# Pooling and gated attention block followed by modulated attention and MLP block

A Trainium2 kernel in raw Bass, and a series of changes to it. Each change is traced through the code, then its result is given.

The kernel streams weight units from `wall` through a three-slot `raw` ring, splits each unit except the "ada" ones into a high and a low F32R part on ScalarE and VectorE, and multiplies with three matmuls per product through `three`. Each engine has a `Lane` that records instructions together with the semaphore counts they must wait for, and `run` replays them as `wait_ge` and `then_inc`. While a projection accumulates, `fill` pops attention work from `queue`, `flush` steps the generators in `pend`, and `pump` runs weight splits and "ada" pieces from `bg`. Eight PSUM banks are shared, in part through `Ring` objects, and the `free` tokens of each `Bank` order the next writer after the last reader. SBUF buffers are reused by closing one `ExitStack` and opening another, and the new writers wait for tokens of the old readers.

## The inputs

The reference program's inputs, by name, type and shape:

~~~text
x: float32 [1, 512, 1024]
meta_tokens: float32 [16, 1024]
norm_g: float32 [1, 1024]
w_in: float32 [1, 1024, 5128]
b_forget: float32 [1, 8]
pool_w: float32 [1, 4, 128, 128]
pool_scale: float32 [1, 512]
w_up_pool: float32 [1, 512, 1024]
w_up_attn: float32 [1, 512, 1024]
w_out: float32 [1, 1024, 1024]
final_norm_g: float32 [1024]
c_2: float32 [1, 1024]
g_norm1_2: float32 [1, 1024]
w_in_2: float32 [1, 1024, 3072]
g_q_2: float32 [1, 64]
g_k_2: float32 [1, 64]
rel_bias_2: float32 [1, 8, 257]
w_o_2: float32 [1, 1024, 1024]
g_norm2_2: float32 [1, 1024]
w1_2: float32 [1, 1024, 4096]
w2_2: float32 [1, 4096, 1024]
w_ada_2: float32 [1, 1024, 6144]
b_ada_2: float32 [1, 6144]
~~~

## The kernel

This version passes the check below. Parts that the changes do not touch are left out, as marked.

~~~python
from contextlib import ExitStack
import concourse.bass as bass
from concourse import mybir
F32 = mybir.dt.float32
F32R = mybir.dt.float32r
ALU = mybir.AluOpType
ACT = mybir.ActivationFunctionType
AX = mybir.AxisListType
D = 1024
SEQ = 512
META = 16
TOK = META + SEQ
UNIT = 2048
RATE_CA, RATE_SB, RATE_WO = 1.5, 2, 2.5
NEG = -1.0e30
EPS = 1e-6
C_U, C_ZP, C_Q, C_K, C_V, C_ZA, C_F, C_GP, C_GA = 0, 512, 1024, 1536, 2048, 2560, 3072, 3080, 4104
ORDER_1 = (("qk", 0), ("qk", 1), ("uz", 0), ("qk", 2), ("uz", 1), ("qk", 3), ("uz", 2), ("uz", 3))
def plan():
    ada = [("ada", "w_ada_2", kt, g) for g in range(3) for kt in range(8)]
    out = [("rows", "w_in", kh, C_V) for kh in range(2)]
    out += [("cols", "w_in", C_ZA + 256 * j, C_ZA + 256 * j + 128) for j in range(2)]
    for kind, p in ORDER_1:
        out.append(("cols", "w_in", (C_Q if kind == "qk" else C_U) + 128 * p, (C_K if kind == "qk" else C_ZP) + 128 * p))
    for e in range(4):
        n = (1, 2, 2) if e == 3 else (2, 1, 2)
        for i, d in enumerate((2 * e, 2 * e + 1)):
            out.append(("cols", "w_in", C_GP + 128 * d, C_GA + 128 * d))
            out += [ada.pop(0) for _ in range(n[i])]
        out.append(("up", "", e, 0))
        out += [ada.pop(0) for _ in range(n[2])]
    for ch in range(2):
        for kh in range(2):
            out.append(("rows", "w_out", kh, 512 * ch))
            out.append(ada.pop(0))
    out += [("rows", "w_in_2", kh, 2560) for kh in range(2)]
    for p in range(4):
        out.append(("cols", "w_in_2", 1536 + 128 * p, 2048 + 128 * p))
    out += [("rows", "w_in_2", kh, 1024) for kh in range(2)]
    for p in range(4):
        out.append(("cols", "w_in_2", 128 * p, 512 + 128 * p))
    for ch in range(2):
        for kh in (1, 0):
            out.append(("rows", "w_o_2", kh, 512 * ch))
    for q in range(4):
        for j in range(4):
            out.append(("cols", "w1_2", 1024 * q + 256 * j, 1024 * q + 256 * j + 128))
        for ch in range(2):
            for kh in range(2):
                out.append(("rows", "w2_2", 2 * q + kh, 512 * ch))
    assert not ada
    return out
class Sig:
    def __init__(self, sem, step):
        self.sem, self.step, self.n = sem, step, 0
    def now(self):
        return (self, self.n)
class Lane:
    def __init__(self):
        self.ops, self.seen = [], {}
    def __call__(self, method, *args, w=(), s=None, **kw):
        need = {}
        stack = [w]
        while stack:
            one = stack.pop()
            if one is None:
                continue
            if isinstance(one, tuple) and len(one) == 2 and isinstance(one[0], Sig):
                if self.seen.get(one[0], 0) < one[1]:
                    self.seen[one[0]] = need[one[0]] = one[1]
            else:
                stack.extend(one)
        self.ops.append((list(need.items()), method, args, kw, s))
        if s is None:
            return None
        s.n += s.step
        return s.now()
    def run(self, eng):
        for need, method, args, kw, s in self.ops:
            for sig, v in need:
                eng.wait_ge(sig.sem, v)
            ins = method(*args, **kw)
            if s is not None:
                ins.then_inc(s.sem, s.step)
class Bank:
    def __init__(self, ap):
        self.ap, self.free, self.busy = ap, [], False
    def freed(self, *tokens):
        self.free, self.busy = list(tokens), False
class Ring:
    def __init__(self, banks, flush):
        self.banks, self.n, self.flush = banks, 0, flush
    def next(self):
        self.n += 1
        b = self.banks[(self.n - 1) % len(self.banks)]
        while b.busy:
            self.flush()
        return b
def program(nc, x, meta, wall, wf, poolw, params, fng, bada, rel, out):
    units = plan()
    crows = nc.dram_tensor("c_rows", (8, TOK), F32, kind="Internal").ap()
    kept = nc.dram_tensor("x_kept", (4, 128, D), F32, kind="Internal").ap()
    A, V, G, T, SY = nc.scalar, nc.vector, nc.gpsimd, nc.tensor, nc.sync
    with ExitStack() as ctx:
        def sb(name, shape, dt=F32, where=ctx):
            return where.enter_context(nc.sbuf_tensor(name, shape, dt))
        sigs = {}
        def S(name, step=1):
            if name not in sigs:
                sigs[name] = Sig(ctx.enter_context(nc.semaphore("s_" + name)), step)
            return sigs[name]
        def DS(name):
            return S(name, 16)
        pe, act, dve, pool, sp = Lane(), Lane(), Lane(), Lane(), Lane()
        psum = ctx.enter_context(nc.psum_tensor("psum", [128, 8, 512], F32))
        banks = [Bank(psum[:, i, :]) for i in range(8)]
        NR, NH = 3, 2
# ... lines 118 to 121 left out
        hl = sb("hl", [128, 8, TOK], F32R)
        ah = sb("ah", [128, 8, SEQ], F32R)
        al = sb("al", [128, 8, SEQ], F32R)
        ident = sb("ident", [128, 128])
        ones = sb("ones", [128, TOK])
        blk = sb("blk", [128, 128])
        eps = sb("eps", [128, 1])
        mis = sb("mis", [128, 2112])
        gt = sb("gt", [128, 2, D])
        sgt = sb("sgt", [128, 2056])
        two = sb("two", [128, 2, SEQ])
        tmp = sb("tmp", [128, 2, SEQ])
        cols = sb("cols", [128, 4, 8])
        prm = sb("prm", [128, 39])
        cact = sb("cact", [128, 8])
        half = sb("half", [128, 16])
        sm = sb("sm", [128, 512])
        ccol = sb("ccol", [128, 4, 8])
        acc = mis[:, 0:2048]
        c_ng, c_ps, c_g1, c_g2, c_c, c_gqk, c_bf = (prm[:, 0:8], prm[:, 8:12], prm[:, 12:20], prm[:, 20:28],
                                                    prm[:, 28:36], prm[:, 36:38], prm[:, 38:39])
        pool(G.memset, ones[:, :], 1.0, s=S("p_const"))
        pool(G.memset, half[:, :], -0.5, s=S("p_const"))
        pool(G.memset, eps[:, :], EPS, s=S("p_const"))
        t = pool(G.memset, ident[:, :], 0.0, s=S("p_const"))
        pool(G.affine_select, out=ident[:, :], in_=ident[:, :], compare_op=ALU.not_equal, fill=1.0, base=0,
             pattern=[[-1, 128]], channel_multiplier=1, w=t, s=S("p_const"))
        t = pool(G.memset, blk[:, :], 0.0, s=S("p_const"))
        pool(G.memset, blk[0:64, 0:64], 1.0, w=t, s=S("p_const"))
        t_const = pool(G.memset, blk[64:128, 64:128], 1.0, w=t, s=S("p_const"))
        st = {"dma": 0, "split": 0, "w": 0, "use": 0, "rate": 0, "due": 0, "ring": None,
              "last": sum(u[0] != "ada" for u in units) - 1}
        bg = []
        landed, slot_free, parts_of, done, ada = {}, {}, {}, {}, {"free": None}
        def load():
            n = st["dma"]
            if n < len(units):
                st["dma"] += 1
                landed[n] = sp(SY.dma_start, raw[:, n % NR, :], wall[n], w=slot_free.get(n - NR),
                               s=DS(f"d_w{n % NR}"))
        def ada_unit(n):
            _, _, kt, g = units[n]
            def clear():
                ada_finish()
                t0 = pool(G.memset, acc, 0.0, w=ada["free"], s=S("p_acc"))
                ada["t"] = [sp(SY.dma_start, acc[0:1, :], bada[g:g + 1, :], w=t0, s=DS("d_bada"))] * 4
            def piece(i):
                def run():
                    c = slice(512 * i, 512 * i + 512)
                    ada["t"][i] = dve(V.scalar_tensor_tensor, acc[:, c], raw[:, n % NR, c], cact[:, kt:kt + 1],
                                      acc[:, c], ALU.mult, ALU.add, w=[landed[n], ada["t"][i], t_cact],
                                      s=S("v_acc"))
                    if i == 3:
                        slot_free[n] = ada["t"][3]
                        load()
                        if kt == 7:
                            ada["ready"] = (g, ada["t"][3])
                return run
            if kt == 0:
                bg.append(clear)
            bg.extend(piece(i) for i in range(4))
        def split_next():
            while st["split"] < len(units) and units[st["split"]][0] == "ada":
                st["split"] += 1
                ada_unit(st["split"] - 1)
            n = st["split"]
            if n >= len(units):
                return
            st["split"] += 1
# ... lines 191 to 193 left out
            def piece(j):
                c = slice(512 * j, 512 * j + 512)
                r = raw[:, n % NR, c]
                def upper():
                    parts.append([act(A.activation, wh[:, i, c], r, ACT.Copy, w=[landed[n], done.get(w - NH)],
                                      s=S("a_wh"))])
                def lower():
                    t = parts[j]
                    t.append(dve(V.tensor_tensor, wl[:, i, c], r, wh[:, i, c].bitcast(F32), ALU.subtract,
                                 w=[t[0], done.get(w - NH)], s=S("v_wl")))
                    if j == 3:
                        slot_free[n] = list(t)
                        load()
# ... lines 207 to 210 left out
        def ada_finish():
            if "ready" not in ada:
                return
            ring = st["ring"]
            g, tk = ada.pop("ready")
            ends = []
            for hf in range(2):
# ... lines 218 to 227 left out
                else:
# ... lines 229 to 240 left out
                    b.free = [t2]
                ends.append(t)
                mod_tok[which] = t2
            ada["free"] = ends
        queue, pend = [], []
        def flush():
            for g in list(pend):
                if next(g, True):
                    pend.remove(g)
        def rotating(bk):
            return Ring(bk, flush)
        def begin(g):
            next(g)
            pend.append(g)
        def settle():
            while pend:
                flush()
        def pump(left):
            for _ in range(-(-len(bg) // max(left, 1))):
                bg.pop(0)()
        def fill(n):
            st["due"] += n
            while st["due"] >= 1:
                st["due"] -= 1
                if queue:
                    queue.pop(0)()
        def drain():
            while queue:
                queue.pop(0)()
            settle()
        class Parts:
            def __init__(self, w):
                self.parts = parts_of[w]
            def __getitem__(self, j):
                while len(self.parts) <= j or len(self.parts[j]) < 2:
                    bg.pop(0)()
                return self.parts[j]
        class Unit:
            def __init__(self):
                w = self.w = st["use"]
                st["use"] += 1
                self.h, self.l = wh[:, w % NH, :], wl[:, w % NH, :]
                while st["w"] <= min(w + 1, st["last"]):
                    split_next()
                self.t, self.left = Parts(w), 8
            def slot(self):
                if self.left:
                    pump(self.left)
                    self.left -= 1
                if self.left == 4:
                    ada_finish()
            def over(self, t):
                done[self.w] = t
                pump(1)
        def three(bank, lh, ll, rh, rl, first, last, w=None, s=None):
            pe(T.matmul, bank, lh, rh, start=first, stop=False, skip_group_check=True, w=w)
            pe(T.matmul, bank, lh, rl, start=False, stop=False, skip_group_check=True)
            return pe(T.matmul, bank, ll, rh, start=False, stop=last, skip_group_check=True, s=s)
        def group_cols(u, bank, src, src_tok, sub=0, base=None, nk=8, c0=0, n=SEQ, k0=0):
            for k in range(nk):
                o = (k * 256 + sub * 128) if base is None else base + 128 * k
                t = three(bank.ap[:, 0:n], u.h[:, o:o + 128], u.l[:, o:o + 128], src[0][:, k0 + k, c0:c0 + n],
                          src[1][:, k0 + k, c0:c0 + n], k == 0, k == nk - 1,
                          w=[src_tok[k0 + k], u.t[o // 512], bank.free if k == 0 else None],
                          s=S("t_mm") if k == nk - 1 else None)
                if n == SEQ:
                    if k % 2:
                        u.slot()
                    fill(st["rate"])
            return t
        def group_rows(src, src_tok, tiles, bank_of, evac, khs=(0, 1), before=None, mid=None):
            for kh in khs:
                if mid and kh == khs[1]:
                    mid()
                u = Unit()
                outer = before is not None and kh == khs[0]
                n = len(tiles)
                for i, k in ([(i, k) for k in range(4) for i in range(n)] if outer
                             else [(i, k) for i in range(n) for k in range(4)]):
                    c0, b = tiles[i], bank_of[i]
                    kk = 4 * kh + k
                    if before and i == 0:
                        before(kk)
                    t = three(b.ap, src[0][:, kk, c0:c0 + 128], src[1][:, kk, c0:c0 + 128],
                              u.h[:, 512 * k:512 * k + 512], u.l[:, 512 * k:512 * k + 512],
                              kh == khs[0] and k == 0, kh == khs[1] and k == 3,
                              w=[src_tok[kk], u.t[k], b.free if kh == khs[0] and k == 0 else None],
                              s=S("t_mm") if k == 3 else None)
                    if k % 2:
                        u.slot()
                    if k == 3 and kh == khs[1]:
                        evac(i, b, t)
                    fill(st["rate"])
                u.over(t)
            return t
        def split_sb(hi, lo, src, w):
            t1 = act(A.activation, hi, src, ACT.Copy, w=w, s=S("a_hi"))
            return [t1, dve(V.tensor_tensor, lo, src, hi.bitcast(F32), ALU.subtract, w=[t1, w], s=S("v_lo"))]
        def rstd(w, i, n, inv, rows=128):
            v = sm[0:rows, i:i + n]
            t = pool(G.tensor_scalar, v, v, inv, EPS, ALU.mult, ALU.add, w=w, s=S("p_ms"))
            return pool(G.tensor_tensor, v, v, half[0:rows, 0:n], ALU.pow, w=[t, t_const], s=S("p_rstd"))
        def square_sum(src, i, w, rows=128):
            j = tmp[0:rows, :, :].rearrange("p a b -> p (a b)")
            return act(A.activation, j, src, ACT.Square, accum_out=sm[0:rows, i:i + 1],
                       w=[w, S("a_sq").now(), S("v_tmp").now()], s=S("a_sq"))
        def transposed(tiles, ring, take):
            toks = {}
            def one(kt):
                b = ring.next()
                for i, (src, tk) in enumerate(tiles):
                    t = pe(T.transpose, b.ap[:, 128 * i:128 * i + 128], src[:, 128 * kt:128 * kt + 128],
                           ident[:, :], w=[tk, t_const, b.free if i == 0 else None],
                           s=S("t_tp") if i == len(tiles) - 1 else None)
                toks[kt] = take(kt, b, t)
            def ahead(kt):
                while len(toks) < min(8, kt + 4):
                    one(len(toks))
            return toks, ahead
# ... lines 360 to 390 left out
        def take_first(kt, b, t):
            g, o = c_ng[:, kt:kt + 1], hh[:, kt, META:TOK]
            t1 = act(A.activation, o, b.ap, ACT.Copy, scale=g, w=t, s=S("a_hi"))
            t2 = dve(V.scalar_tensor_tensor, hl[:, kt, META:TOK], b.ap, g, o.bitcast(F32), ALU.mult,
                     ALU.subtract, w=[t1, t], s=S("v_lo"))
            b.free = [t1, t2]
            return [t1, t2, t_hm]
# ... lines 398 to 401 left out
        class Att:
# ... lines 403 to 415 left out
            def score(self, h, i):
# ... lines 417 to 425 left out
                P = self.p[:, h % 2, self.off[i]:self.off[i] + m + n]
# ... lines 427 to 560 left out
        def do_score(att, h, i):
            def run():
                flush()
                begin(att.score(h, i))
            return run
        def do_turn(att, h, j):
            def run():
                flush()
                while any(4 * h + i not in att.tok for i in range(max(j, 0), 4)):
                    flush()
                begin(att.turn(h, j))
            return run
        def do_value():
            def run():
                flush()
                att, h, j = lag.pop(0)
                while j not in att.ptt:
                    flush()
                att.value(h, j)
            return run
        def push_head(att, h):
            scores = [do_score(att, h, i) for i in (3, 2, 1, 0)] if att else []
            if last_head:
                a, ph = last_head.pop()
                for j in [3, 2, 1, 0] + ([-1] if a.m else []):
                    queue.append(do_turn(a, ph, j))
                    queue.append(lambda x=(a, ph, j): lag.append(x) or (len(lag) > 2 and do_value()()))
                    if scores:
                        queue.append(scores.pop(0))
            queue.extend(scores)
            if att:
                last_head.append((att, h))
            else:
                queue.extend([lambda: lag and do_value()()] * 2)
        def push_pair(att, p):
            push_head(att, 2 * p)
            push_head(att, 2 * p + 1)
        def scored(att, p):
            while p >= 0 and any(4 * h + i not in att.begun for h in (2 * p, 2 * p + 1) for i in range(4)):
                queue.pop(0)()
        def value_parts(att, rows_of):
            def evac(i, b, t):
                r = rows_of[i]
                src = b.ap[0:r, :].rearrange("p (h c) -> p h c", h=8)
                hi, lo = att.v2[0:r, i, :, 0:64], att.v2[0:r, i, :, 64:128]
                t1 = act(A.activation, hi, src, ACT.Copy, w=[t, att.vfree()], s=S("a_hi"))
                t2 = dve(V.tensor_tensor, lo, src, hi.bitcast(F32), ALU.subtract, w=[t1, t, att.vfree()],
                         s=S("v_lo"))
                b.free = [t1, t2]
                att.vtok = [t1, t2]
            return evac
        ub, us, pw = mis[:, 0:528], (mis[:, 528:1056], mis[:, 1056:1584]), mis[:, 1584:2096]
        za = gt.rearrange("p a b -> p (a b)").rearrange("p (a b) -> p a b", a=4)
        zp = two
        t_pw = act(A.dma_start, pw, poolw, s=DS("d_pw"))
        first.close()
        b1 = ExitStack()
        v2 = sb("v2", [128, 5, 8, 128], F32R, where=b1)
        p_sb = sb("p_sb", [128, 2, 4 * META + 1280], where=b1)
        pth = sb("pth", [128, 1280 + SEQ], F32R, where=b1)
        ptl = sb("ptl", [128, 1280 + SEQ], F32R, where=b1)
        q_sb = sb("q_sb", [128, 2, SEQ], where=b1)
        k_sb = sb("k_sb", [128, 2, TOK], where=b1)
        cb = sb("cb", [128, 2, TOK], where=b1)
        tring = rotating([banks[3], banks[6]])
        fg = Att("fg", META, v2, p_sb, (pth, ptl), tring, rotating([banks[2], banks[7]]), rotating([banks[4], banks[5]]), 4)
        fg.vfree = lambda: S("t_tp").now()
        def row_of_c(h):
            i = h % 2
            fg.extra[h] = (cb[:, i, :], sp(SY.dma_start, cb[:, i, :], crows[h:h + 1, :].to_broadcast([128, TOK]),
                                           w=[t_crow, first_over, fg.used.get(h - 2)], s=DS(f"d_cb{i}")))
        fg.prepare = row_of_c
        group_rows(hs, h_tok, [META, META + 128, META + 256, META + 384, 0], banks[0:4] + [banks[7]],
                   value_parts(fg, [128, 128, 128, 128, META]), before=ahead)
        pr = rotating(banks[0:2])
        t = act(A.activation, sm[:, 300:308], c_c, ACT.Sigmoid, w=t_small, s=S("a_c"))
        t_cact = dve(V.tensor_tensor, cact[:, :], c_c, sm[:, 300:308], ALU.mult, w=[t, t_small], s=S("v_c"))
        fb, fmb = banks[5], banks[6]
        for (b, c0, n) in ((fmb, 0, META), (fb, META, SEQ)):
            for k in range(8):
                t = three(b.ap[:, 0:n], wfh[:, k, :], wfl[:, k, :], hh[:, k, c0:c0 + n], hl[:, k, c0:c0 + n],
                          k == 0, k == 7, w=[tw, h_tok[k], b.free], s=S("t_mm") if k == 7 else None)
        dve(V.tensor_scalar, fa[:, 0:META], fmb.ap[:, 0:META], c_bf, None, ALU.add, w=[t, t_small], s=S("v_f"))
        ta = dve(V.tensor_scalar, fa[:, META:TOK], fb.ap, c_bf, None, ALU.add, w=t, s=S("v_f"))
        fb.free, fmb.free = [ta], [ta]
        tb = act(A.activation, fe[:, :], fa[:, :], ACT.Abs, w=ta, s=S("a_f"))
        tb = act(A.activation, fe[:, :], fe[:, :], ACT.Exp, scale=-1.0, w=tb, s=S("a_f"))
        tb = act(A.activation, fe[:, :], fe[:, :], ACT.Ln, bias=1.0, w=tb, s=S("a_f"))
        ta = dve(V.scalar_tensor_tensor, fa[:, :], fa[:, :], 0.0, fe[:, :], ALU.min, ALU.subtract, w=[ta, tb],
                 s=S("v_f"))
        ta = dve(V.tensor_tensor_scan, fc[:, :], ones[:, :], fa[:, :], 0.0, ALU.mult, ALU.add, w=[ta, t_const],
                 s=S("v_f"))
        t_crow = sp(SY.dma_start, crows, fc[0:8, :], w=ta, s=DS("d_c"))
        first_over = [S("t_tp").now(), S("t_mm").now()]
        fg.pfree = first_over
        row_of_c(0)
        def columns_of_c():
            for i in range(4):
                t = pe(T.transpose, fb.ap[:, 128 * i:128 * i + 128], fc[:, META + 128 * i:META + 128 * i + 128],
                       ident[:, :], w=[ta, fb.free], s=S("t_tp"))
            t2 = dve(V.tensor_copy, ccol[:, :, :], fb.ap.rearrange("p (i c) -> p i c", i=4)[:, :, 0:8], w=t,
                     s=S("v_cc"))
            fb.free = [t2]
            return t, t2
        def gate(dst, b, t, w):
            t1 = act(A.activation, dst, b.ap, ACT.Sigmoid, w=[t, w], s=S("a_z"))
            t2 = dve(V.tensor_tensor, dst, b.ap, dst, ALU.mult, w=[t1, t], s=S("v_z"))
            b.free = [t1, t2]
            return t2
        for j in range(2):
            u = Unit()
            for sub in range(2):
                b = pr.next()
                t = group_cols(u, b, hs, h_tok, sub, c0=META)
                fg.za[2 * j + sub] = (za[:, 2 * j + sub, :], gate(za[:, 2 * j + sub, :], b, t, None))
            u.over(t)
            if j == 0:
                t_cp, t_cc = columns_of_c()
        def group_all(u, sub, dst, w):
            both, n = [pr.next(), tring.next()], TOK // 2
            fg.tring = rotating([b for b in tring.banks if b is not both[1]])
            for k in range(8):
                o = k * 256 + sub * 128
                for i, b in enumerate(both):
                    t = three(b.ap[:, 0:n], u.h[:, o:o + 128], u.l[:, o:o + 128], hh[:, k, n * i:n * i + n],
                              hl[:, k, n * i:n * i + n], k == 0, k == 7,
                              w=[h_tok[k], u.t[o // 512], b.free if k == 0 else None],
                              s=S("t_mm") if k == 7 else None)
                if k % 2:
                    u.slot()
                fill(st["rate"])
            for i, b in enumerate(both):
                b.free = [act(A.activation, dst[:, n * i:n * i + n], b.ap[:, 0:n], ACT.Copy, w=[t, w], s=S("a_m"))]
            fg.tring = tring
            return both[1].free[0], t
        st["rate"] = 1
        late = []
        def project_qk(p):
            i = p % 2
            u = Unit()
            scored(fg, p - 2)
            old = [fg.pair_over.get(p - 2), first_over]
            b = pr.next()
            t = group_cols(u, b, hs, h_tok, 0, c0=META)
            tq = act(A.activation, q_sb[:, i, :], b.ap, ACT.Copy, scale=0.125, w=[t, old], s=S("a_q"))
            b.free = [tq]
            tk, t = group_all(u, 1, k_sb[:, i, :], old)
            u.over(t)
            fg.qk[p] = (q_sb[:, i, :], k_sb[:, i, :], [tq, tk])
            push_pair(fg, p)
        def project_uz(p):
            i = p % 2
            u = Unit()
            if late:
                queue.insert(min(3, len(queue)), late.pop())
            tu, t = group_all(u, 0, ub, used["ub"])
            src, lo, tt = ub, 0, [tu, used["us"]]
            for s_ in range(p + 1):
                dst, dd = us[s_ % 2], 1 << s_
                lo += dd
                tt = dve(V.tensor_tensor, dst[:, lo:TOK], src[:, lo:TOK], src[:, lo - dd:TOK - dd], ALU.add,
                         w=tt, s=S("v_u"))
                src = dst
            pd = us[(p + 1) % 2][:, META:TOK]
            tt = dve(V.scalar_tensor_tensor, pd, src[:, META:TOK], 1.0 / (2 << p), ub[:, META:TOK], ALU.mult,
                     ALU.subtract, w=tt, s=S("v_u"))
            used["ub"] = tt
            b = pr.next()
            t = group_cols(u, b, hs, h_tok, 1, c0=META)
            u.over(t)
            yo = zp[:, i, :]
            tz = gate(yo, b, t, used.get(("zp", p - 2)))
            def product():
                b = tring.next()
                t = pe(T.matmul, b.ap, pw[:, 128 * p:128 * p + 128], pd, start=True, stop=True,
                       w=[tt, t_pw, b.free], s=S("t_y"))
                used["us"] = t
                t3 = dve(V.scalar_tensor_tensor, yo, b.ap, c_ps[:, p:p + 1], yo, ALU.mult, ALU.mult, w=[t, tz],
                         s=S("v_y"))
                b.free = [t3]
                used["zp", p] = at_tok[p] = split_sb(ah[:, p, :], al[:, p, :], yo, t3)
            late.append(product)
        used = {"us": None, "ub": None}
        for kind, p in ORDER_1:
# ... lines 745 to 748 left out
        push_head(None, None)
        late.pop()()
        ada["free"] = [used["us"], used["ub"]]
        sg = sgt[:, 0:2048].rearrange("p (a b) -> p a b", a=4)
# ... lines 753 to 755 left out
        for e_ in range(4):
            sgo = {}
            for dd in range(2):
                u = Unit()
                for sub in range(2):
                    b = pr.next()
                    t = group_cols(u, b, hs, h_tok, sub, c0=META)
                    n = 2 * dd + sub
                    sgo[n] = act(A.activation, sg[:, n, :], b.ap, ACT.Sigmoid, w=[t, sg_used.get(n)], s=S("a_g"))
                    b.free = [sgo[n]]
                u.over(t)
            if e_ == 0:
                drain()
                st["rate"] = 0
                b1.close()
                b1_over = [S("t_pv").now(), S("t_tp").now(), S("a_pt").now(), S("v_pt").now(), at_tok[7],
                           S("v_s").now()]
                st["za"] = at_tok[7]
                w1 = ExitStack()
                x1 = sb("x1", [128, 4, D], where=w1)
                gf = sb("gf", [128, D], where=w1)
                w1a = ExitStack()
# ... lines 778 to 801 left out
        t1s, normed, chains, t_kept, m_over = {}, {}, [], [], []
        def tick():
            for g in list(chains):
                if next(g, True):
                    chains.remove(g)
# ... lines 807 to 823 left out
        def evac_out(ch):
            def evac(i, b, t):
                o = x1[:, i, 512 * ch:512 * ch + 512]
                t1s[i, ch] = dve(V.tensor_tensor, o, b.ap, o, ALU.add, w=[t, t_x1[i]], s=S("v_r"))
                b.free = [t1s[i, ch]]
                if ch:
                    tick()
                    chains.append(both_norms(i))
            return evac
# ... lines 833 to 841 left out
        def take_mod(j, old):
            def take(kt, b, t):
                o, d = kt % 2, two[:, kt % 2, :]
                t0 = dve(V.tensor_scalar, d, b.ap, cols[:, j + 1, kt:kt + 1], cols[:, j, kt:kt + 1], ALU.mult,
                         ALU.add, w=[t, mod_tok[{0: 0, 2: 3}[j]], mod_tok[{0: 1, 2: 4}[j]], two_used[o]],
                         s=S("v_two"))
                b.free = [t0]
                two_used[o] = split_sb(hh[:, kt, 0:SEQ], hl[:, kt, 0:SEQ], d, [t0, old])
                return two_used[o]
            return take
# ... lines 852 to 870 left out
        def norm_over():
            return [t_kept, S("t_tp").now(), S("a_sq").now(), S("v_xn").now()]
        ca.vfree = norm_over
        def table(h):
            i = h % 2
            t = sp(SY.dma_start, bt[i], rel[h], w=[sg_used[0], sg_used[1], ca.used.get(h - 2)], s=DS(f"d_bt{i}"))
            ca.extra[h] = (bt[i], pool(G.memset, bt[i][0:64, 448:512], NEG, w=t, s=S("p_bt")))
# ... lines 878 to 887 left out
        def place(g):
            if g >= 3:
                att, p = (ca, g - 3) if g < 7 else (sbk, g - 7)
                scored(att, p)
                return qs[g % 3], att.pair_over[p]
            return qs[g % 3], [x1_over, ada["free"]]
        def other_banks():
            settle()
            mine = ca.o["bank"]
            bk = [banks[0], banks[1], banks[3], banks[2] if mine is banks[7] else banks[7]]
            return mine, bk
# ... lines 899 to 915 left out
        def project_ca(p):
# ... lines 917 to 932 left out
            def scale(sub):
# ... lines 934 to 937 left out
                yield
                t1 = act(A.activation, sq[:, sub, :], b.ap, ACT.Ln, scale=1.0 / 64, bias=eps[:, :], w=t,
                         s=S("a_ln"))
                b.freed(t1)
                t1 = act(A.activation, sq[:, sub, :], sq[:, sub, :], ACT.Exp, scale=-0.5, w=t1, s=S("a_ln"))
                yield
                ca.qk[p][2].append(dve(V.tensor_tensor, qk[sub], qk[sub], sq[:, sub, :], ALU.mult,
                                       w=[t1, got[sub][1]], s=S("v_q")))
                ss["sq"] = ca.qk[p][2][-1]
            for sub in range(2):
                queue.insert(min(2 * sub + 2, len(queue)), lambda sub=sub: flush() or begin(scale(sub)))
            push_pair(ca, p)
        for p in range(4):
            project_ca(p)
        mine, bk = other_banks()
        ca.tring, ca.oring = rotating([banks[6]]), rotating([mine])
        group_rows(hs2, h_tok, [0, 128, 256, 384], bk, value_parts(sbk, [128] * 4))
        ca.tring, ca.oring = tring, oring
        st["rate"] = RATE_SB
        for p in range(4):
            project_sb(p)
# ... lines 959 to 961 left out
        def attention_over():
            drain()
            st["rate"] = 0
            b2.close()
            kp["over"] = [S("t_pv").now(), S("t_tp").now(), S("a_pt").now(), S("v_pt").now(), at_tok[3]]
            kp["x"], kp["xn"] = sb("x1b", [128, 4, D], where=w2), sb("xnb", [128, 4, D], where=w2)
            for i in range(4):
                t_x1[i] = sp(SY.dma_start, kp["x"][:, i, :], kept[i], w=[kp["over"], t_kept], s=DS(f"d_x{i}"))
            tmp_used.update({0: S("v_tmp").now(), 1: at_tok[3]})
        tmp_used, t_x1 = {}, {}
        res = {}
        def add_gated(j, ch):
            def evac(i, b, t):
                o = kp["x"][:, i, 512 * ch:512 * ch + 512]
                d = tmp[:, i % 2, :]
                t1 = dve(V.tensor_tensor, d, b.ap, gt[:, j, 512 * ch:512 * ch + 512], ALU.mult,
                         w=[t, mod_tok[{0: 2, 1: 5}[j]], tmp_used[i % 2], S("a_sq").now()], s=S("v_tmp"))
                b.free = [t1]
                res[i, ch] = tmp_used[i % 2] = dve(V.tensor_tensor, o, o, d, ALU.add,
                                                   w=[t1, t_x1[i], res.get((i, ch))], s=S("v_tmp"))
            return evac
        normed = {}
        def norm_again(i):
            xi = kp["x"][:, i, :]
            t = square_sum(xi, 420 + i, [res[i, 0], res[i, 1]])
            yield
            r = rstd(t, 420 + i, 1, 1.0 / D)
            yield
            t = dve(V.tensor_scalar, kp["xn"][:, i, :], xi, sm[:, 420 + i:421 + i], None, ALU.mult,
                    w=[r, kp["over"]], s=S("v_xn"))
            normed[i] = (kp["xn"][:, i, :], t)
        def evac_o(ch):
            add = add_gated(0, ch)
            def evac(i, b, t):
                add(i, b, t)
                if ch:
                    tick()
                    chains.append(norm_again(i))
            return evac
        mine, bk = other_banks()
        for a_ in (ca, sbk):
            a_.tring, a_.oring = rotating([banks[6]]), rotating([mine])
        tiles = [0, 128, 256, 384]
        st["rate"] = RATE_WO
        group_rows((ah, al), at_tok, tiles, bk, evac_o(0), (1, 0), mid=attention_over)
        t = group_rows((ah, al), at_tok, tiles, [banks[4], banks[5], banks[6], mine], evac_o(1), (1, 0))
        x1 = kp["x"]
        at_free[0] = t
        h_over = S("t_mm").now()
        while chains:
            tick()
        two_used = [ss["sq"], ss["sq"]]
        h_tok, ahead = transposed([normed[i] for i in range(4)], rotating(banks[0:4]), take_mod(2, h_over))
        r_sb = two
        tmp_used = {0: S("a_sq").now(), 1: S("a_sq").now()}
        pr = rotating(banks[0:4])
        r_used = [None, None]
        a_old = at_free[0]
        s2 = (sgt[:, 0:512], sgt[:, 512:1024])
        s_used = [[ca.used[6], ca.used[7]]] * 2
        t_out = []
        for q in range(4):
            for j in range(4):
                u = Unit()
                start = q == 0 and j == 0
                if start:
                    for k in range(8):
                        ahead(k)
                        for sub in range(2):
                            o = k * 256 + sub * 128
                            t = three(banks[4 + sub].ap, u.h[:, o:o + 128], u.l[:, o:o + 128], hs2[0][:, k, 0:SEQ],
                                      hs2[1][:, k, 0:SEQ], k == 0, k == 7,
                                      w=[h_tok[k], u.t[o // 512], banks[4 + sub].free if k == 0 else None],
                                      s=S("t_mm") if k == 7 else None)
                        u.slot()
                for sub in range(2):
# ... lines 1038 to 1040 left out
                    else:
                        b = pr.next()
                        t = group_cols(u, b, hs2, h_tok, sub)
                    t1 = act(A.activation, r_sb[:, sub, :], b.ap, ACT.Relu, w=[t, r_used[sub] or two_used[sub]], s=S("a_r"))
                    t2 = dve(V.scalar_tensor_tensor, s2[sub], b.ap, 0.0, r_sb[:, sub, :], ALU.max, ALU.mult,
                             w=[t1, t, s_used[sub]], s=S("v_r2"))
                    r_used[sub] = t2
                    b.free = [t1, t2]
                    s_used[sub] = at_tok[n] = split_sb(ah[:, n, :], al[:, n, :], s2[sub], [t2, a_old])
                u.over(t)
            for ch in range(2):
                bk = banks[4:8] if ch == 0 else banks[0:4]
                evac = add_gated(1, ch)
                def last(i, b, t, evac=evac, ch=ch):
                    evac(i, b, t)
                    t_out.append(act(A.dma_start, out[128 * i:128 * i + 128, 512 * ch:512 * ch + 512],
                                     x1[:, i, 512 * ch:512 * ch + 512], w=res[i, ch], s=DS("d_out")))
                t = group_rows((ah, al), at_tok, [0, 128, 256, 384], bk, last if q == 3 else evac)
# ... lines 1059 to 1062 left out
        def _(eng):
            sp.run(eng)
            eng.wait_ge(t_crow[0].sem, t_crow[1])
            for s_, v in t_kept:
                eng.wait_ge(s_.sem, v)
        @block.scalar
        def _(eng):
            act.run(eng)
            eng.wait_ge(t_out[-1][0].sem, t_out[-1][1])
        @block.vector
        def _(eng):
            dve.run(eng)
        @block.gpsimd
        def _(eng):
            pool.run(eng)
        @block.tensor
        def _(eng):
            pe.run(eng)
def kernel(x, meta_tokens, norm_g, w_in, b_forget, pool_w, pool_scale, w_up_pool, w_up_attn, w_out, final_norm_g,
# ... lines 1082 to 1087 left out
    def columns(v):
        return np.ascontiguousarray(np.asarray(v).reshape(-1, 128).T)
# ... lines 1090 to 1102 left out
    f = np.tile(a["w_in"][:, C_F:C_F + 8], (1, 16)).reshape(8, 128, 128).transpose(1, 0, 2)
    far = np.clip(384 + np.arange(128)[:, None] - np.arange(512)[None, :], -128, 128) + 128
    rel = np.asarray(rel_bias_2)[0][:, far]
    arrays = {
# ... lines 1107 to 1111 left out
        "params": np.concatenate([
            columns(np.asarray(norm_g)[0]), columns(np.asarray(pool_scale)[0]), columns(np.asarray(g_norm1_2)[0]),
            columns(np.asarray(g_norm2_2)[0]), columns(np.asarray(c_2)[0]),
            np.stack([np.tile(np.asarray(g_q_2)[0], 2), np.tile(np.asarray(g_k_2)[0], 2)], 1),
            np.tile(np.asarray(b_forget)[0], 16).reshape(128, 1)], 1),
# ... lines 1117 to 1122 left out
    args = [nc.dram_tensor("in_" + n, v.shape, mybir.dt.from_np(v.dtype), kind="ExternalInput").ap()
            for n, v in arrays.items()]
    out = nc.dram_tensor("out", (SEQ, D), F32, kind="ExternalOutput").ap()
# ... lines 1126 to 1129 left out
~~~

## The check

Each version is built for the chip and then run in the instruction-level simulator with its race detector on. The run must end, and the outputs must be finite and agree with the reference within bounds. A version can fail by a data race (a PSUM bank conflict among them), a semaphore race, a deadlock, NaN or inf, wrong values, a read of memory that it has not written, or a refusal by the build. The simulator fills memory that was never written with NaN and refuses most reads of bytes that still belong to an earlier tile.

## Change 1, to the kernel above

~~~diff
--- before.py
+++ after.py
@@ -11,7 +11,7 @@
 META = 16
 TOK = META + SEQ
 UNIT = 2048
-RATE_CA, RATE_SB, RATE_WO = 1.5, 2, 2.5
+RATE_FG, RATE_CA, RATE_SB, RATE_WO = 1.5, 1.5, 2, 2.5
 NEG = -1.0e30
 EPS = 1e-6
 C_U, C_ZP, C_Q, C_K, C_V, C_ZA, C_F, C_GP, C_GA = 0, 512, 1024, 1536, 2048, 2560, 3072, 3080, 4104
@@ -23,7 +23,7 @@
     for kind, p in ORDER_1:
         out.append(("cols", "w_in", (C_Q if kind == "qk" else C_U) + 128 * p, (C_K if kind == "qk" else C_ZP) + 128 * p))
     for e in range(4):
-        n = (1, 2, 2) if e == 3 else (2, 1, 2)
+        n = (0, 1, 1) if e == 0 else (2, 2, 2)
         for i, d in enumerate((2 * e, 2 * e + 1)):
             out.append(("cols", "w_in", C_GP + 128 * d, C_GA + 128 * d))
             out += [ada.pop(0) for _ in range(n[i])]
@@ -262,8 +262,7 @@
             st["due"] += n
             while st["due"] >= 1:
                 st["due"] -= 1
-                if queue:
-                    queue.pop(0)()
+                queue.pop(0)() if queue else flush()
         def drain():
             while queue:
                 queue.pop(0)()
~~~

The change redistributes the "ada" units among the four e groups of plan(), makes fill() call flush() when queue is empty, and adds an otherwise unseen constant RATE_FG. Two things are to be checked: whether generators stepped by flush() inside group_cols, group_rows or group_all take only banks no open accumulation holds, and whether each group of "ada" units reaches ada_finish before mod_tok is read.

`do_score`, `do_turn` and `do_value` each call `flush()` before their own work, so queued items already step generators at these `fill` points. The rings of `fg` hold banks 3 and 6, 2 and 7, and 4 and 5, while `pr` holds 0 and 1. `group_all` also holds one `tring` bank, but sets `fg.tring` to the other one for its loop. Beside the later attention, `other_banks` settles first, and `tring` and `oring` shrink to bank 6 and `mine`, which `bk` excludes. A `flush()` on an empty queue therefore reaches no accumulating bank.

The new counts place "ada" units cumulatively at 0, 1, 2, then 4, 6, 8, then 10, 12, 14, then 16, 18, 20, and the `w_out` loop adds 4, which makes 24. Units 0 to 7 now end after the "up" unit of e = 1. From unit 16 on, the positions are unchanged. `bg` is popped in order, `clear` calls `ada_finish()` before the next group's memset, and `slot` calls it at `left == 4`. `take_mod` and `add_gated` come after the `w_out` units, when groups 0 and 1 are finished and group 2 stands where it stood before the change, so their `mod_tok` entries exist.

Verdict: it passes the check.

Result: the version passed the check.

## Change 2, to the kernel above

~~~diff
--- before.py
+++ after.py
@@ -712,7 +712,7 @@
             i = p % 2
             u = Unit()
             if late:
-                queue.insert(min(3, len(queue)), late.pop())
+                queue.insert(min(8, len(queue)), late.pop())
             tu, t = group_all(u, 0, ub, used["ub"])
             src, lo, tt = ub, 0, [tu, used["us"]]
             for s_ in range(p + 1):
~~~

The change queues the previous pair's product() at position 8 at most, instead of 3, when project_uz starts the next pair. Two things are to be checked: whether used[("zp", p - 2)] is set before gate writes that half of zp, and whether product() has been popped and has set used["us"] before project_uz reads used["us"] after group_all.

`product()` of pair p - 2 is queued by `project_uz(p - 1)`. At index 8 it is popped by the first `fill` of the `group_cols` there, and sets `used["zp", p - 2]`. `gate` in `project_uz(p)` runs afterwards, so that token exists.

`group_all` calls `fill` eight times at rate 1, which pops entries 0 to 7. After the first head, a head's push is five turns with their lambdas plus four scores, 14 entries, so a later pair is 28. `project_qk(3)` empties the queue before it pushes such a pair, so `project_uz(2)` starts with 28, adds one and pops 16, which leaves 13 for `project_uz(3)`. The product of pair 2 goes to index 8 and is still queued when `tt` becomes `[tu, used["us"]]`. That token names the matmul of pair 1. The products of pairs 0 and 1 are late in the same way.

At p = 3 the `s_ = 1` add on VectorE writes `us[1]` from column 3, waiting only for the add before it. The product of pair 2, issued on TensorE during the following `group_cols`, reads `pd`, which is `us[1][:, META:TOK]`. No semaphore orders that matmul before the add, so the write races with the read.

Verdict: it fails with a data race.

Result: the version failed with a data race.

~~~text
RaceCondition: Single-core race (core 0)
WRITE(mis) without proper synchronization with prior op READ(mis) which is PE instruction #1057, but this WRITE is only synchronized with PE instructions through #1052.
Prior Instruction I-6747 :  PE Matmult wait:S[s_v_u]>=9 out=[dt.float32@psum_set+1536:[[4096, 128], [1, 512]]] in=[dt.float32@mis_set+1072:[[2112, 128], [1, 512]], dt.float32@mis_set+1840:[[2112, 128], [1, 128]]] start_tensor_calc=True stop_tensor_calc=True tile_size=(128, 128) tile_position=(0, 0)  update:S[s_t_y]++1
Current Instruction I-2769 : DVE TensorTensor wait:S[s_v_u]>=10 out=[dt.float32@mis_set+1059:[[2112, 128], [1, 525]]] in=[dt.float32@mis_set+531:[[2112, 128], [1, 525]], dt.float32@mis_set+529:[[2112, 128], [1, 525]]] op=AluOpType.add  update:S[s_v_u]++1
~~~

## Change 3, to the kernel above

~~~diff
--- before.py
+++ after.py
@@ -142,12 +142,12 @@
                                                     prm[:, 28:36], prm[:, 36:38], prm[:, 38:39])
         pool(G.memset, ones[:, :], 1.0, s=S("p_const"))
         pool(G.memset, half[:, :], -0.5, s=S("p_const"))
-        pool(G.memset, eps[:, :], EPS, s=S("p_const"))
         t = pool(G.memset, ident[:, :], 0.0, s=S("p_const"))
         pool(G.affine_select, out=ident[:, :], in_=ident[:, :], compare_op=ALU.not_equal, fill=1.0, base=0,
              pattern=[[-1, 128]], channel_multiplier=1, w=t, s=S("p_const"))
         t = pool(G.memset, blk[:, :], 0.0, s=S("p_const"))
         pool(G.memset, blk[0:64, 0:64], 1.0, w=t, s=S("p_const"))
+        pool(G.memset, eps[:, :], EPS, s=S("p_const"))
         t_const = pool(G.memset, blk[64:128, 64:128], 1.0, w=t, s=S("p_const"))
         st = {"dma": 0, "split": 0, "w": 0, "use": 0, "rate": 0, "due": 0, "ring": None,
               "last": sum(u[0] != "ada" for u in units) - 1}
@@ -712,7 +712,7 @@
             i = p % 2
             u = Unit()
             if late:
-                queue.insert(min(3, len(queue)), late.pop())
+                queue.insert(min(8, len(queue)), late.pop())
             tu, t = group_all(u, 0, ub, used["ub"])
             src, lo, tt = ub, 0, [tu, used["us"]]
             for s_ in range(p + 1):
~~~

The change moves the memset of eps behind the first two memsets of blk, and queues the previous pair's product() at position 8 at most instead of 3. Two things are to be checked: whether used["us"] already names the previous product()'s matmul when project_uz reads it after group_all, and whether every reader of eps waits for an s_p_const count that covers the moved memset.

`group_all` makes eight `fill` calls at rate 1 and pops entries 0 to 7. `project_uz(3)` finds 13 entries, so the product of pair 2 at index 8 is still queued when `used["us"]` is read. The adds into `us[1]` then do not wait for the matmul reading it. This is a real fault, but it lies far into the projections, long after the constants at the start of the pool lane.

The `s_p_const` counts are now `ones` 1, `half` 2, `ident` 3, `affine_select` 4, `blk` 5, `blk[0:64, 0:64]` 6, `eps` 7, `blk[64:128, 64:128]` 8. `t_const` is 8 and covers `eps`; ACT's `bias=eps[:, :]` follows transposes that waited for it.

The last memset still has `w=t`, count 5, already in `seen`, so it issues without waiting for `eps`. Core 4 writes partitions 64-79 of `eps`. The `blk` write starts at 64, and counted from there core 0 has its first sixteen partitions, 64-79. The Trainium skill ("GPSIMD Engine Reference") says nothing but an instruction's own implementation synchronises the cores between consecutive instructions, so two cores write those partitions unordered. This hazard is met first.

Verdict: it fails with a data race.

Result: the version failed with a data race.

~~~text
RaceCondition: Serialization hazard (Pool instruction with Q7 core 4 writing SBUF partitions 64-79 then Pool instruction with Q7 core 0 writing SBUF partitions 64-79): the earlier instruction is Pool instruction #12 and engine Pool is only synchronized with Pool instructions through #10 when the current instruction issues; two Q7 cores both reading, or both writing, the same 16 SBUF partitions at the same time can corrupt data and hang the Pool engine (seen on trn2 hardware). Make the Pool engine wait for the earlier instruction's completion before it issues the current one.
Earlier instruction:
I-4986 :  PL Memset out=[dt.float32@eps_set:[[1, 128], [1, 1]]] mode=Const constant=897988541  update:S[s_p_const]++1
Current instruction:
[cut]
~~~

## Change 4, to the kernel above

~~~diff
--- before.py
+++ after.py
@@ -995,8 +995,7 @@
             def evac(i, b, t):
                 add(i, b, t)
                 if ch:
-                    tick()
-                    chains.append(norm_again(i))
+                    begin(norm_again(i))
             return evac
         mine, bk = other_banks()
         for a_ in (ca, sbk):
@@ -1004,16 +1003,17 @@
         tiles = [0, 128, 256, 384]
         st["rate"] = RATE_WO
         group_rows((ah, al), at_tok, tiles, bk, evac_o(0), (1, 0), mid=attention_over)
+        st["rate"] = 1
         t = group_rows((ah, al), at_tok, tiles, [banks[4], banks[5], banks[6], mine], evac_o(1), (1, 0))
         x1 = kp["x"]
         at_free[0] = t
         h_over = S("t_mm").now()
-        while chains:
-            tick()
+        settle()
+        st["rate"] = 0
         two_used = [ss["sq"], ss["sq"]]
         h_tok, ahead = transposed([normed[i] for i in range(4)], rotating(banks[0:4]), take_mod(2, h_over))
         r_sb = two
-        tmp_used = {0: S("a_sq").now(), 1: S("a_sq").now()}
+        tmp_used = {i: S("v_tmp").now() for i in range(2)}
         pr = rotating(banks[0:4])
         r_used = [None, None]
         a_old = at_free[0]
~~~

The change starts norm_again with begin and finishes it with settle() instead of chains and tick(), sets st["rate"] to 1 around the second group_rows, and rebuilds tmp_used from s_v_tmp. Two things are to be checked: whether add_gated's next writes to tmp still wait for the last square_sum through s_a_sq, and whether all four normed entries exist before transposed reads them.

`square_sum` uses all of `tmp` as its output and waits for `S("a_sq").now()` and `S("v_tmp").now()`. `begin` runs `norm_again(i)` up to its first `yield`, so the square of tile i is on ACT's lane as soon as `evac` for that tile returns. The first write in `add_gated` has `S("a_sq").now()` in its own `w`, taken when it is recorded. It therefore waits for the preceding square in the second `group_rows`, and for all four in the MLP loop. The rebuilt `tmp_used` supplies the `s_v_tmp` count, which covers the earlier VectorE reads of `tmp`, so every earlier user is waited for.

`attention_over` calls `drain()`, which empties `queue` and `pend`. With `queue` empty, `fill` at rate 1 pops nothing. The four generators then stand in `pend` at their first `yield`. In `settle()` one `flush` runs `rstd` for each, and the next runs the `tensor_scalar`, stores `normed[i]` and ends the generator. `settle()` returns only once `pend` is empty, so `transposed` finds `normed[0]` to `normed[3]` with their tokens.

Verdict: it passes the check.

Result: the version passed the check.
